# A change to a kernel

A Trainium2 kernel in raw Bass. Each change is traced through the code before it is run; then its result is given, and at the end why.

## The inputs

From the reference program:

~~~python
D_MODEL = 1024
BATCH = 1
SEQ = 1024
DEPTH = 1
N_HEADS_ATTN = 8
N_KV_GROUPS = 2
HEADS_PER_GROUP = N_HEADS_ATTN // N_KV_GROUPS
HEAD_DIM = 64
ATTN_WIDTH = N_HEADS_ATTN * HEAD_DIM
KV_WIDTH = N_KV_GROUPS * HEAD_DIM
CMP_BLOCK = 32
CMP_STRIDE = 16
CMP_HIDDEN = 2 * HEAD_DIM
SEL_BLOCK = 64
N_SEL = 16
WINDOW = 512
SEL_QCHUNK = 32
WIN_QBLOCK = 128
ROPE_THETA = 10000.0
FORCE_SCORE = 1.0e4
MASK_VALUE = -1.0e30
SSM_WIDTH = 256
SSM_GROUP = 16
SSM_GROUPS = SSM_WIDTH // SSM_GROUP
SSM_STATE = 64
DT_MIN = 0.001
DT_MAX = 0.1
NORM_EPS = 1e-6
N_BRANCHES = 2
IN_SPLITS = (ATTN_WIDTH, 6 * KV_WIDTH, 3 * N_HEADS_ATTN, ATTN_WIDTH,
             SSM_WIDTH, SSM_WIDTH, N_BRANCHES * D_MODEL)
IN_WIDTH = sum(IN_SPLITS)
IN_OFFSETS = tuple(int(v) for v in np.cumsum(IN_SPLITS)[:-1])
kernel_name = "hybrid_nsa_s5_gated_block"
~~~

The reference program's inputs, by name, type and shape:

~~~text
x: float32 [1, 1024, 1024]
c: float32 [1, 1024]
w_ada: float32 [1, 1024, 3072]
b_ada: float32 [1, 3072]
norm_gain: float32 [1, 1024]
w_in: float32 [1, 1024, 4376]
pe_cmp_k: float32 [1, 32, 64]
w_cmp_k1: float32 [1, 2048, 128]
b_cmp_k1: float32 [1, 128]
w_cmp_k2: float32 [1, 128, 64]
pe_cmp_v: float32 [1, 32, 64]
w_cmp_v1: float32 [1, 2048, 128]
b_cmp_v1: float32 [1, 128]
w_cmp_v2: float32 [1, 128, 64]
lam_re: float32 [1, 16, 64]
lam_im: float32 [1, 16, 64]
log_dt: float32 [1, 16]
b_re: float32 [1, 16, 64, 16]
b_im: float32 [1, 16, 64, 16]
c_re: float32 [1, 16, 16, 64]
c_im: float32 [1, 16, 16, 64]
d_skip: float32 [1, 256]
w_glu: float32 [1, 256, 512]
w_proj_attn: float32 [1, 512, 1024]
w_proj_ssm: float32 [1, 256, 1024]
w_out: float32 [1, 1024, 1024]
final_gain: float32 [1024]
~~~

## The kernel

This version passes the check below. Parts that the changes do not touch are left out, as marked.

~~~python
import math
import numpy as np
import concourse.bass as bass
from concourse import mybir
P = 128
SEQ = 1024
D_MODEL = 1024
KT = D_MODEL // P
ST = SEQ // P
HALF = 512
NC_HALF = SEQ // HALF
HEADS, GROUPS, HD = 8, 2, 64
# ... lines 13 to 22 left out
SG, SC, SS = 16, 16, 64
SW = SG * SC
SSM_T = SG // 2
CH = 8
NCH = SEQ // CH
# ... lines 28 to 37 left out
U_, ZS_, Q0_, Q1_, KC_, Z0_, KS_, KW_, Z1_ = range(9)
CW = 280
R_H = 16544
R_K = R_H + 65536
R_V = R_K + 32768
R_Q = R_V + 8448
R_Z = R_Q + 16384
# ... lines 45 to 47 left out
def shape_tables():
# ... lines 49 to 53 left out
    rope = np.concatenate([cos, cos, -sin, sin], axis=1)
# ... lines 55 to 68 left out
class Chain:
    def __init__(self, eng, sem):
        self.eng, self.sem, self.n = eng, sem, 0
    def mark(self, ins):
        self.n += 1
        ins.then_inc(self.sem, 1)
    def wait(self):
        self.eng.wait_ge(self.sem, self.n)
    def link(self, ins):
        self.mark(ins)
        self.wait()
def head_units():
# ... lines 81 to 87 left out
    for c in range(NC_HALF):
        order = range(4) if c == 0 else (3, 0, 1, 2, 4, 5, 6, 7)
        for j in order:
            q0, q1 = max(P * j, HALF * c), min(P * (j + WIN_TILES + 1), HALF * (c + 1))
            last = j + WIN_TILES
            units.append((2, c, j, q0, q1, P * j >= HALF * c, HALF * c <= P * last < HALF * (c + 1)))
    return units
LAG = 3
# ... lines 96 to 106 stand in the diff
    nu = len(units)
    plan = opening_plan()
    last_of = {}
    for u, t in enumerate(units):
# ... lines 111 to 114 left out
    for e in range(total + LAG + 4):
# ... lines 116 to 136 left out
        if more and u in (18, 19):
            parts += [[("MC", h + 1, 2 * (u - 18)), ("MC", h + 1, 2 * (u - 18) + 1)]]
# ... lines 139 to 145 stand in the diff
        n += step[0] == "MM" or (step[0] == "MQ" and step[1] > 0) or (step[0] == "ND" and step[2] == 3)
        b7_after[step] = n
    return units, plan, b7_after
def build(nc, x, c, w_ada, b_ada, norm_gain, w_in, pe_cmp_k, w_cmp_k1, b_cmp_k1, w_cmp_k2,
# ... lines 150 to 152 left out
    F, R, B = mybir.dt.float32, mybir.dt.float32r, mybir.dt.bfloat16
    ALU, ACT, AX = mybir.AluOpType, mybir.ActivationFunctionType, mybir.AxisListType
    def at(name, shape, dt, offset):
        return nc.alloc_sbuf_tensor_at(name, shape, dt, offset=offset)
# ... lines 157 to 167 left out
    qa = at("qa", [P, 4, ST, P], F, R_Q)
# ... lines 169 to 194 left out
    rope = const("rope", [P, ST, 2, HD], F)
    rt1 = const("rt1", [P, 256], F)
    rt2 = const("rt2", [P, 256], F)
    kcat = [const(f"kcat{s}", [P, GROUPS, 2, HD], R) for s in range(2)]
# ... lines 199 to 239 left out
    cp = [at(f"cp{r}", [P, SSM_T, 9, SC], F, R_K + 4608 * r) for r in range(2)]
    gt = [at(f"gt{r}", [P, SSM_T, P], F, R_K + 9216 + 4096 * r) for r in range(2)]
    toep = at("toep", [P, SG, P], F, R_K + 17408)
    b_r = at("b_r", [P, SSM_T, NCH], F, R_K + 25600)
    gs = [at(f"gs{r}", [P, SSM_T, CH, SC], F, R_K + 17408 + 4096 * r) for r in range(2)]
    klag = at("klag", [SC, SG, CH * SC], F, R_Z)
    b_i = at("b_i", [P, SSM_T, NCH], F, R_Z)
    zi = at("zi", [P, SSM_T, NCH], F, R_Z + 4096)
    zr = at("zr", [P, SSM_T, NCH], F, R_K + 9216)
    ur = at("ur", [P, 2, CH, NCH], F, R_Q)
    ut = at("ut", [P, SG, NCH], F, R_Z + 8192)
    ecos = at("ecos", [P, SSM_T, NCH], F, R_V)
    esin = at("esin", [P, SSM_T, NCH], F, R_V + 4096)
    etmp = at("etmp", [P, SSM_T, NCH], F, R_Q + 8192)
# ... lines 254 to 262 stand in the diff
    w2 = [at(f"w2_{r}", [P, HD], F, R_V + 5632 + 1024 + 256 * r) for r in range(2)]
    w2d = at("w2d", [P, 2, HD], F, R_V + 5632 + 1536)
    pec = [at(f"pec{r}", [P, PAIRS], F, R_V + 5632 + 2048 + 64 * r) for r in range(2)]
    b1c = [at(f"b1c{r}", [P, 1], F, R_V + 5632 + 2176 + 32 * r) for r in range(2)]
# ... lines 267 to 307 left out
    bank = [nc.alloc_psum_tensor(f"bank{i}", [P, HALF], F) for i in range(2)]
# ... lines 309 to 312 left out
    bank = [b[:, :] for b in bank]
# ... lines 314 to 319 left out
    units, plan, b7_after = attention_plan()
    NU = len(units)
# ... lines 322 to 331 left out
    s_unit = sem("s_unit")
    s_evd, s_eva = sem("s_evd"), sem("s_eva")
    s_tr, s_trf = sem("s_tr"), sem("s_trf")
# ... lines 335 to 337 left out
    def once(name):
        if name not in s_one:
            s_one[name] = sem("s_" + name)
        return s_one[name]
# ... lines 342 to 350 stand in the diff
        return [slice(0, HALF), slice(HALF, SEQ)] if k == 0 else [slice(0, SEQ)]
    def read_count(table, n):
        return sum(1 for w, _ in unit_list[:n] if table[w])
    def unit_bank(n):
        w, i = unit_list[n]
        if w == U_:
            return bank[i]
# ... lines 358 to 368 stand in the diff
    ud = nc.dram_tensor("ud", (SW, CH, NCH), F, kind="Internal").ap()
    with nc.Block() as block:
        @block.sync
        def _(sp):
# ... lines 373 to 393 left out
            for w in range(len(CHUNKS)):
                if w == Z1_:
                    sp.wait_ge(s_unit, unit_no[(KS_, ST - 1)] + 1)
# ... lines 397 to 401 left out
                if w == Q0_:
                    for ct_ in range(2):
                        sp.wait_ge(s_eva, 2 * (ct_ + 1))
                        sp.dma_start(ud[P * ct_:P * ct_ + P], ur[:, ct_, :, :]).then_inc(once("uw"), 16)
                    sp.wait_ge(once("uw"), 32)
                    for j in range(CH):
                        sp.dma_start(ut[SC * j:SC * j + SC, :, :], ud.rearrange("(g c) j n -> j c g n", c=SC)[j])\
                          .then_inc(once("ut"), 16)
                if w == Q1_:
                    sp.wait_ge(once("lags"), 1)
# ... lines 412 to 418 stand in the diff
                    sp.wait_ge(once("gluo"), 4)
                    for r, (a, b, pe) in enumerate(((w_cmp_k1, w_cmp_k2, pe_cmp_k),
# ... lines 421 to 423 left out
                    sp.wait_ge(s_tr, first["kc"] + 8)
# ... lines 425 to 474 left out
        def _(pool):
            ch = Chain(pool, s_ch_p)
            def tt(o, a, b, op):
                return nc.gpsimd.tensor_tensor(o, a, b, op)
# ... lines 479 to 545 left out
            for r, (a, b, op) in enumerate(((0, 1, ALU.subtract), (1, 0, ALU.add))):
                ch.link(tt(gs[r][:, :, :, :], pw_rev(4), bb4(a), ALU.mult))
                ch.link(tt(gtmp, pw_rev(5), bb4(b), ALU.mult))
                tt(gs[r][:, :, :, :], gs[r][:, :, :, :], gtmp, op).then_inc(once("gs"), 1)
                pool.wait_ge(once("gs"), r + 1)
# ... lines 551 to 563 left out
            nc.gpsimd.tensor_scalar(cp[1][:, :, :, :], cp[1][:, :, :, :], -1.0, None, ALU.mult)\
                .then_inc(once("cp"), 1)
# ... lines 566 to 573 left out
            pool.wait_ge(s_tr, first["gt"] + 4)
            ch.link(nc.gpsimd.memset(toep[:, :, :], 0.0))
            pool.wait_ge(s_trf, first["klag"] + 4)
# ... lines 577 to 579 left out
            tt(klag[:, :, 0:SC], klag[:, :, 0:SC], dtmp[:, :, :], ALU.add).then_inc(once("lags"), 1)
            pool.wait_ge(once("lags"), 1)
            pool.wait_ge(once("efn"), 2)
            ch.link(tt(ecos[:, :, :], ecos[:, :, :], ecos[:, :, :], ALU.mult))
            nc.gpsimd.tensor_scalar(ecos[:, :, :], ecos[:, :, :], -2.0, 1.0, ALU.mult, ALU.add)\
                .then_inc(once("ecos"), 1)
            def split_w(w):
# ... lines 587 to 593 stand in the diff
                pool.wait_ge(once("glusig"), n + 1)
                v = so[:, nb, cc * HALF:(cc + 1) * HALF]
                tt(v, v, sg[:, :], ALU.mult).then_inc(once("glugate"), 1)
            split_w(6)
            pool.wait_ge(once("cmpdone"), GROUPS)
# ... lines 599 to 605 left out
            for step in [("PQ", 0)] + plan:
# ... lines 607 to 625 left out
                elif step[0] == "ND" and step[2] == 3 and step[1] % 6 >= 2:
# ... lines 627 to 635 left out
                    dst = qa[:, h // 2, 4 * cc:4 * cc + 4, HD * (h % 2):HD * (h % 2) + HD]
                    tt(dst, dst, otmp[:, :, :], ALU.add).then_inc(once("norm"), 1)
# ... lines 638 to 643 left out
            for n in range(2 * KT):
                k, hf = divmod(n, 2)
                dst = gacc[:, HALF * hf:HALF * hf + HALF]
# ... lines 647 to 661 left out
        def _(act):
            ch = Chain(act, s_ch_a)
            def a(o, i, fn=ACT.Copy, **kw):
                return nc.scalar.activation(o, i, fn, **kw)
# ... lines 666 to 693 left out
            def split_w(w):
                n = CHUNKS[w][1]
                act.wait_ge(s_raw, 16 * (w + 1))
                if w >= 2:
                    act.wait_ge(s_unit, unit_no[(w - 1, 0)])
                a(w_parts(w)[0][:, :, 0:n], w_raw(w)[:, :, 0:n]).then_inc(s_whi, 1)
# ... lines 700 to 706 left out
            def fill(n):
                act.wait_ge(s_tr, n + 1)
                return bank[n % 2]
# ... lines 710 to 714 left out
            for i in range(UU):
                ct_, cc = divmod(i, 2)
                act.wait_ge(s_unit, UU)
                if i == 0:
                    act.wait_ge(s_hlo, NH)
                a(ur[:, ct_, :, 64 * cc:64 * cc + 64], unit_bank(i).rearrange("p (n j) -> p j n", j=CH))\
                    .then_inc(s_eva, 1)
            split_w(2)
            for i in range(4):
                nb, cc = divmod(i, 2)
                n = unit_no[(ZS_, i)]
                act.wait_ge(s_unit, n + 1)
# ... lines 727 to 742 stand in the diff
            for q in range(4):
                r, th = divmod(q, 2)
                bk = fill(first["bu"] + q)
                dst = (b_r, b_i)[r]
                if q == 2:
# ... lines 748 to 754 stand in the diff
                    act.wait_ge(once("rot"), 1)
# ... lines 756 to 767 stand in the diff
                n = unit_no[(KC_, i)]
                act.wait_ge(s_evd, read_count(reads_d, n + 1))
                if i >= 4:
# ... lines 771 to 795 stand in the diff
                act.wait_ge(s_unit, n + 1)
# ... lines 797 to 803 stand in the diff
                act.wait_ge(once("hbias"), r + 1)
                a(hid[r][:, :], bank[r][:, 0:GROUPS * NCMP], ACT.Gelu_apprx_tanh, bias=hb[:, r:r + 1])\
                    .then_inc(once("hidev"), 1)
            def key_high(m):
                bk = fill(key_fill(m))
                b, i = divmod(m, ST)
                a(k1[b][:, :, P * i:P * i + P], bk[:, 0:2 * P].rearrange("p (g s) -> p g s", g=GROUPS))\
                    .then_inc(once("k1"), 1)
            def attention_step(step):
                if step[0] == "Z" and step[3] < KT:
                    return
                elif step[0] == "Z":
                    n = unit_no[(Z1_, step[1])]
                    act.wait_ge(s_unit, n + 1)
                    a(zs[:, step[1], 256:512], unit_bank(n)[:, 0:256], ACT.Silu).then_inc(s_eva, 1)
                elif step[0] == "KT":
                    key_high(step[1])
                elif step[0] == "GS":
                    act.wait_ge(s_evd, read_count(reads_d, unit_no[(KS_, 0)]))
                    a(gates[:, :, :], gates[:, :, :], ACT.Sigmoid).then_inc(once("gates"), 1)
                elif step[0] == "PQ":
                    h = step[1]
                    if h == 0:
                        act.wait_ge(s_unit, unit_no[(Z1_, 0)])
                        act.wait_ge(once("qrot"), 2 * ST)
                    if h == 1:
                        act.wait_ge(s_tr, first["q"] + 2)
# ... lines 831 to 836 left out
                elif step[0] == "MQ" and step[1] == 0:
                    hf = step[2]
                    bk = fill(first["q"] + hf)
                    act.wait_ge(s_trf, first["q"] + hf)
                    a(q1[0][:, hf * HALF:(hf + 1) * HALF], bk).then_inc(s_trf, 1)
# ... lines 842 to 849 left out
                elif step[0] == "S":
                    e = step[1]
                    br, cc, j, lo, hi_, dg, bd = units[e % NU]
# ... lines 853 to 855 left out
                    a(pt[e % NPT][:, 0:hi_ - lo], bank[e % 2][:, 0:hi_ - lo], ACT.Exp).then_inc(once("exp"), 1)
                    a(phi[e % NPT][:, 0:hi_ - lo], bank[e % 2][:, 0:hi_ - lo], ACT.Exp).then_inc(once("exp"), 1)
# ... lines 858 to 866 left out
            for m in range(2 * ST):
                if m == ST + 4:
                    split_w(Z1_)
                act.wait_ge(once("krot"), m + 1)
                if m >= 2:
# ... lines 872 to 879 stand in the diff
            def split_d(n):
# ... lines 881 to 897 left out
            for nb in range(KT):
                for kind in range(2):
                    for cc in range(NC_HALF):
# ... lines 901 to 904 left out
                        a(dsig[:, :], bank[2 * (m % 4)], ACT.Sigmoid).then_inc(once("dsig"), 1)
# ... lines 906 to 927 left out
        def _(dve):
            ch = Chain(dve, s_ch_d)
            V = nc.vector
            def tt(o, a, b, op):
                return V.tensor_tensor(o, a, b, op)
# ... lines 933 to 969 left out
            def split_w(w):
                n = CHUNKS[w][1]
                dve.wait_ge(s_whi, w + 1)
                hi, lo = w_parts(w)
                tt(lo[:, :, 0:n], w_raw(w)[:, :, 0:n], f(hi[:, :, 0:n]), ALU.subtract).then_inc(s_wlo, 1)
# ... lines 975 to 981 left out
            split_w(1)
            dve.wait_ge(s_small, 16 * 5)
            V.tensor_copy(maskb[:, :, :], mload[:, :, :]).then_inc(s_masks, 1)
# ... lines 985 to 990 stand in the diff
                a1 = rt1[:, 0:width].rearrange("p (h a d) -> p h a d", h=hn, a=2)
                a2 = rt2[:, 0:width].rearrange("p (h a d) -> p h a d", h=hn, a=2)
                shp = [P, hn, 2, HD // 2]
                cv = rope[:, i, 0, :].rearrange("p (a d) -> p a d", a=2).unsqueeze(1).to_broadcast(shp)
                sv = rope[:, i, 1, :].rearrange("p (a d) -> p a d", a=2).unsqueeze(1).to_broadcast(shp)
                ch.mark(tt(a1, v, cv, ALU.mult))
                ins = tt(a2, v[:, :, ::-1, :], sv, ALU.mult)
                if last_read:
# ... lines 999 to 1028 stand in the diff
                yield ch.link(V.memset(b_i[:, :, 0:1], 0.0))
                yield ch.link(tt(zR, bR, eC, ALU.mult))
                yield ch.link(tt(zI, bI, eS, ALU.mult))
                yield ch.link(tt(zR, zR, zI, ALU.add))
                yield ch.link(tt(zI, bR, eS, ALU.mult))
                yield ch.link(tt(bI, bI, eC, ALU.mult))
                yield ch.link(tt(bI, bI, zI, ALU.subtract))
                for t in range(SSM_T):
                    d0 = sm[:, 4, t:t + 1].to_broadcast([P, NCH])
                    ch.mark(V.tensor_tensor_scan(b_r[:, t, :], d0, zr[:, t, :], 0.0, ALU.mult, ALU.add))
                    yield ch.mark(V.tensor_tensor_scan(zi[:, t, :], d0, b_i[:, t, :], 0.0, ALU.mult, ALU.add))
                ch.wait()
                yield ch.link(tt(zR, bR, eC, ALU.mult))
                yield ch.link(tt(bI, zI, eS, ALU.mult))
                yield ch.link(tt(zR, zR, bI, ALU.subtract))
# ... lines 1044 to 1058 stand in the diff
                    dve.wait_ge(once("qrot"), 2 * ST)
                rotate(unit_bank(n), i, P)
                dve.wait_ge(s_evd, read_count(reads_d, n + 1))
                if i >= 4:
                    dve.wait_ge(s_tr, first["kc"] + 4)
                shp = [P, GROUPS, 2, HD]
                ch.wait()
                tt(catc[i % 4][:, 0, :, :, :],
# ... lines 1067 to 1093 stand in the diff
                    dve.wait_ge(once("cmpw"), 16 * 8)
                    dve.wait_ge(once("kcat"), ST)
                    dve.wait_ge(s_tr, first["kc"] + 8)
                else:
                    dve.wait_ge(once("pesum"), n)
                ms = slice(half * PAIRS // 2, (half + 1) * PAIRS // 2)
# ... lines 1100 to 1113 stand in the diff
            V.tensor_copy(w2d[:, :, :], w2[0][:, :].unsqueeze(1).to_broadcast([P, 2, HD])).then_inc(once("w2d"), 1)
            def compressed_keys_values():
                ch.mark(V.memset(f(k1c[:, :, :]), 0.0))
# ... lines 1117 to 1136 left out
                ch.wait()
# ... lines 1138 to 1145 left out
                dve.wait_ge(once("exp"), 2 * e + 2)
                tt(plo[e % NPT][:, 0:n], w[:, 0:n], f(wh[:, 0:n]), ALU.subtract).then_inc(once("plo"), 1)
# ... lines 1148 to 1155 stand in the diff
                    if h >= 1:
                        dve.wait_ge(once("mt"), 2 * h)
                    v = qa[:, h // 2, :, HD * (h % 2):HD * (h % 2) + HD]
# ... lines 1159 to 1165 left out
                elif step[0] == "MX":
                    _, h, i = step
# ... lines 1168 to 1171 left out
                elif step[0] == "MW":
                    _, h, i = step
# ... lines 1174 to 1179 left out
                elif step[0] == "MC":
                    _, h, part = step
# ... lines 1182 to 1194 left out
                elif step[0] == "ND":
                    _, n, part = step
# ... lines 1197 to 1211 left out
                    else:
                        dve.wait_ge(once("wrow"), n + 1)
                        wb = wrow[:, :].unsqueeze(2).to_broadcast([P, 4, HD])
                        if br == 0:
                            dst = qa[:, h // 2, 4 * cc:4 * cc + 4, HD * (h % 2):HD * (h % 2) + HD]
                        else:
                            dst = otmp[:, :, :]
                            if 4 * h + r - 2 >= 1:
                                dve.wait_ge(once("norm"), 4 * h + r - 2)
                        tt(dst, o3[:, :, 0:HD], wb, ALU.mult).then_inc(once("b7"), 1)
            split_w(KW_)
            def key_rows(m):
                b, i = divmod(m, ST)
                fl = key_fill(m)
                dve.wait_ge(s_tr, fl + 1)
                dve.wait_ge(once("k1"), m + 1)
                V.tensor_copy(k2[b][0:HD, :, P * i:P * i + P],
                              bank[fl % 2][0:HD, 0:2 * P].rearrange("p (g s) -> p g s", g=GROUPS))\
                    .then_inc(s_trf, 1)
            for m in range(2 * ST):
# ... lines 1232 to 1235 left out
                dve.wait_ge(s_unit, n + 1)
# ... lines 1237 to 1244 left out
                tt(rt1[:, 0:P], rt1[:, 0:P], rt2[:, 0:P], ALU.add).then_inc(once("krot"), 1)
                tt(vlo[b][:, i, :, :], vsrc, f(vhi[b][:, i, :, 0:HD]), ALU.subtract).then_inc(s_evd, 1)
                dve.wait_ge(once("krot"), m + 1)
                dve.wait_ge(once("khi"), m + 1)
# ... lines 1249 to 1256 stand in the diff
                attention_step(step)
            def split_d(n):
# ... lines 1259 to 1277 left out
            for nb in range(KT):
                for kind in range(2):
                    for cc in range(NC_HALF):
# ... lines 1281 to 1283 left out
                        dst = mt[:, nb, cc * HALF:(cc + 1) * HALF]
                        if kind == 0:
                            tt(dst, bank[2 * (m % 4) + 1], dsig[:, :], ALU.mult).then_inc(once("dmul"), 1)
                        else:
                            tt(dtm[:, :], bank[2 * (m % 4) + 1], dsig[:, :], ALU.mult).then_inc(once("dmul"), 1)
                            dve.wait_ge(once("dmul"), m + 1)
                            tt(dst, dst, dtm[:, :], ALU.add).then_inc(once("merged"), 1)
# ... lines 1291 to 1330 left out
        def _(pe):
            T = nc.tensor
            def mm(o, l, r, start, stop, **kw):
                return T.matmul(o, l, r, start=start, stop=stop, **kw)
            def tr(o, i, rows=P):
                return T.transpose(o, i, ident[0:rows, 0:rows])
# ... lines 1337 to 1387 left out
            def fill_free(n):
                if n >= 2:
                    pe.wait_ge(s_trf, n - 1)
# ... lines 1391 to 1402 left out
            ins.then_inc(s_unit, UU)
            def project(w, tiles=range(ST)):
                pe.wait_ge(s_whi, w + 1)
                pe.wait_ge(s_wlo, w + 1)
                wh, wl = w_parts(w)
                for i in tiles:
                    n = unit_no[(w, i)]
                    bank_free(n)
                    if w == ZS_:
                        nb, cc = divmod(i, 2)
                        cs, ts = slice(P * nb, P * nb + P), slice(cc * HALF, (cc + 1) * HALF)
                        ins = three(unit_bank(n), [(wh[:, k, cs], wl[:, k, cs], ht_hi[:, k, ts], ht_lo[:, k, ts])
                                                   for k in range(KT)])
                    else:
                        width, ts = CHUNKS[w][1], slice(P * i, P * i + P)
                        ins = three(unit_bank(n)[:, 0:width],
                                    [(ht_hi[:, k, ts], ht_lo[:, k, ts], wh[:, k, 0:width], wl[:, k, 0:width])
                                     for k in range(KT)])
                    ins.then_inc(s_unit, 1)
            def project_last(i, k0, k1_):
                n = unit_no[(Z1_, i)]
                if i == 0:
                    pe.wait_ge(s_whi, Z1_ + 1)
                    pe.wait_ge(s_wlo, Z1_ + 1)
                    pe.wait_ge(s_evd, read_count(reads_d, unit_no[(KW_, 6)] + 1))
                elif i == 1:
                    pe.wait_ge(once("cmpdone"), GROUPS)
                elif i == 3:
                    fill_free(first["q"] + 3)
                else:
                    pe.wait_ge(s_eva, read_count(reads_a, n - 1))
                ts = slice(P * i, P * i + P)
                ins = three(unit_bank(n)[:, 0:256],
                            [(ht_hi[:, k, ts], ht_lo[:, k, ts], z1hi[:, k, :], z1lo[:, k, :])
                             for k in range(k0, k1_)], k0 == 0, k1_ == KT)
# ... lines 1438 to 1455 stand in the diff
                fill_free(n)
                s = slice(SS * gp, SS * gp + SS)
                for m in range(4):
                    t = 4 * th + m
                    for r in range(2):
# ... lines 1461 to 1466 stand in the diff
                n = first["bu"] + q
                fill_free(n)
                for m in range(4):
                    t = 4 * th + m
                    for gp in range(2):
                        ins = mm(bank[n % 2][SS * gp:SS * gp + SS, P * m:P * m + P],
# ... lines 1473 to 1530 stand in the diff
                o = bank[r][:, 0:GROUPS * NCMP].rearrange("p (g n) -> p g n", g=GROUPS)
                for m in range(PAIRS):
                    ins = mm(o, w1[r][:, m, :], t2[:, r, :, 2 * m:2 * m + CMP_STRIDE * (NCMP - 1) + 1:CMP_STRIDE],
# ... lines 1534 to 1556 left out
            def attention_step(step):
# ... lines 1558 to 1580 left out
                elif step[0] == "MX":
                    _, h, i = step
# ... lines 1583 to 1599 left out
                elif step[0] == "MW":
                    _, h, i = step
# ... lines 1602 to 1629 left out
                elif step[0] == "S":
# ... lines 1631 to 1633 left out
                    br, cc, j, lo, hi_, dg, bd = units[u]
# ... lines 1635 to 1652 left out
                elif step[0] == "V":
# ... lines 1654 to 1656 left out
                    br, cc, j, lo, hi_, dg, bd = units[u]
# ... lines 1658 to 1685 left out
            def key_transposes(m):
                n = key_fill(m)
                pe.wait_ge(once("klo"), m + 1)
                if m < 2:
                    pe.wait_ge(once("hidev"), 2)
                else:
                    fill_free(n)
                for g in range(GROUPS):
                    ins = tr(bank[n % 2][:, P * g:P * g + P],
                             f(kcat[m % 2][:, g, :, :]).rearrange("p a d -> p (a d)"))
# ... lines 1696 to 1703 stand in the diff
                if step == ("N", 6 * HEADS - 1):
                    pe.wait_ge(once("mwr"), ST * HEADS)
# ... lines 1706 to 1792 left out
~~~

## The check

Each version is built for the chip and then run in the instruction-level simulator with its race detector on. The run must end, and the outputs must be finite and agree with the reference within bounds. A version can fail by a data race, a semaphore race, a deadlock, NaN or inf, wrong values, a read of memory that it has not written, or a refusal by the build. The simulator fills memory that was never written with NaN and refuses most reads of bytes that still belong to an earlier tile.

## Change 1, to the kernel above

~~~diff
--- before.py
+++ after.py
@@ -96,11 +96,12 @@
 def opening_plan():
     def pair(i):
         return [("MX", 0, i), ("MW", 0, i)]
-    plan = [("Z", 0, 0, KT), ("KT", 2 * ST - 1), ("MQ", 0, 0), ("MQ", 0, 1), ("Z", 1, 0, KT)]
+    plan = [("GS",), ("Z", 0, 0, KT), ("KT", 2 * ST - 2), ("KT", 2 * ST - 1), ("PL", 0), ("MQ", 0, 0), ("MQ", 0, 1),
+            ("PQ", 1), ("Z", 1, 0, KT)]
     for i in range(ST):
         plan += pair(i) + [("Z", 2 + i // 2, 4 * (i % 2), 4 * (i % 2) + 4)]
     plan += [("MC", 0, p) for p in range(4)]
-    plan += [("Z", 6, 0, KT), ("MM", 0, 0), ("Z", 7, 0, KT), ("MM", 0, 1), ("GS",), ("PQ", 1)]
+    plan += [("Z", 6, 0, KT), ("MM", 0, 0), ("Z", 7, 0, KT), ("MM", 0, 1), ("PL", 1)]
     return plan
 def attention_plan():
     units = head_units()
@@ -139,7 +140,7 @@
         for group in zip(*parts):
             plan += group
         if more and u == 21 and h + 2 < HEADS:
-            plan.append(("PQ", h + 2))
+            plan += [("PQ", h + 2), ("PL", h + 2)]
     assert pending[-1][0] + 1 < total + LAG + 4 and len(pending) == 6 * HEADS
     b7_after, n = {}, 0
     for step in plan:
@@ -254,9 +255,9 @@
     etmp2 = at("etmp2", [P, SSM_T, NCH], F, R_Q + 12288)
     ytok = at("ytok", [P, CH, SW], F, R_V)
     yt = at("yt", [P, 2, SEQ], F, R_Z)
-    wglu = at("wglu", [P, 2, 512], F, R_K + 13312)
+    wglu = at("wglu", [P, 2, 512], F, R_K + 25600)
     sg = at("sg", [P, HALF], F, R_K + 29696)
-    catc = [at(f"catc{s}", [P, 2, GROUPS, 2, HD], F, R_V + 2048 * s) for s in range(4)]
+    catc = [at(f"catc{s}", [P, 2, GROUPS, 2, HD], F, R_Z + 8192 + 2048 * s) for s in range(4)]
     t2 = at("t2", [P, 2, GROUPS, SEQ], F, R_K)
     w1 = [at(f"w1_{r}", [P, PAIRS, CMP_HIDDEN], F, R_K + 16384 + 8192 * r) for r in range(2)]
     hid = [at(f"hid{r}", [P, GROUPS * NCMP], F, R_V + 5632 + 512 * r) for r in range(2)]
@@ -342,9 +343,9 @@
     UU = 4
     unit_list = [(w, i) for w in range(9) for i in range(4 if w in (U_, ZS_) else ST)]
     unit_no = {u: n for n, u in enumerate(unit_list)}
-    reads_d = {U_: False, ZS_: False, Q0_: True, Q1_: True, KC_: True, Z0_: True, Z1_: False,
+    reads_d = {U_: False, ZS_: False, Q0_: False, Q1_: False, KC_: True, Z0_: True, Z1_: False,
                KS_: True, KW_: True}
-    reads_a = {U_: True, ZS_: True, Q0_: False, Q1_: False, KC_: True, Z0_: True, Z1_: True,
+    reads_a = {U_: True, ZS_: True, Q0_: True, Q1_: True, KC_: True, Z0_: True, Z1_: True,
                KS_: False, KW_: False}
     NH = KT + 1
     def h_parts(k):
@@ -358,11 +359,16 @@
         if w == Z1_:
             return bank[(6, 3, 6, 1, 6, 1, 6, 1)[i]]
         return bank[4 + (n - UU) % 4]
-    FILLS = (["gt"] * 4 + ["klag"] * 4 + ["bu"] * 4 + ["y"] * 4 + ["yt"] * 4
+    FILLS = (["klag"] * 4 + ["gt"] * 4 + ["bu"] * 4 + ["y"] * 4 + ["yt"] * 4
              + ["kc"] * 8 + ["ks"] * 8 + ["kw"] * 8 + ["q"] * 2)
     first = {}
     for n, name in enumerate(FILLS):
         first.setdefault(name, n)
+    KC_ORDER = [("P", KC_, 0), ("P", KC_, 1), ("y",), ("P", KC_, 2), ("yt", 0), ("yt", 1), ("P", KC_, 3),
+                ("yt", 2), ("yt", 3), ("P", KC_, 4), ("kc", 0), ("kc", 1), ("glu", 0), ("kc", 2), ("kc", 3),
+                ("P", KC_, 5), ("glu", 1), ("P", KC_, 6), ("glu", 2), ("P", KC_, 7), ("glu", 3),
+                ("P", Z0_, 0), ("kc", 4), ("kc", 5), ("P", Z0_, 1), ("kc", 6), ("kc", 7)]
+    KC_ORDER += [("P", Z0_, i) for i in range(2, ST)]
     def key_fill(m):
         return first["ks"] + m if m < ST else first["kw"] + m - ST
     C_RE, C_IM = c_re[0], c_im[0]
@@ -412,7 +418,8 @@
                     for i in range(CH):
                         sp.dma_start(toep[SC * i:SC * i + SC, :, SC * i:CH * SC], klag[:, :, 0:(CH - i) * SC])\
                           .then_inc(once("toep"), 16)
-                    sp.wait_ge(s_tr, first["bu"] + 4)
+                if w == Z0_:
+                    sp.wait_ge(once("rot"), 1)
                     sp.dma_start(wglu[:, :, :], w_glu[0].rearrange("(k p) n -> p k n", p=P))\
                       .then_inc(once("wglu"), 16)
                 if w == KS_:
@@ -587,7 +594,6 @@
                 n = CHUNKS[w][1]
                 pool.wait_ge(s_whi, w + 1)
                 tt(wlo[w % 2][:, :, 0:n], wraw[:, :, 0:n], f(whi[w % 2][:, :, 0:n]), ALU.subtract).then_inc(s_wlo, 1)
-            split_w(4)
             split_w(5)
             for n in range(4):
                 nb, cc = divmod(n, 2)
@@ -727,16 +733,26 @@
                 if i == 0:
                     act.wait_ge(s_masks, 3)
                 a(so[:, nb, cc * HALF:(cc + 1) * HALF], unit_bank(n), ACT.Silu).then_inc(s_eva, 1)
+            def query_tile(w, i):
+                n = unit_no[(w, i)]
+                act.wait_ge(s_unit, n + 1)
+                a(qa[:, 2 * (w - Q0_):2 * (w - Q0_) + 2, i, :], unit_bank(n)[:, 0:256].rearrange("p (b d) -> p b d", b=2))\
+                    .then_inc(s_eva, 1)
             split_w(Q1_)
-            for q in range(4):
-                r, th = divmod(q, 2)
-                bk = fill(first["gt"] + q)
-                a(gt[r][:, 4 * th:4 * th + 4, :], bk.rearrange("p (t s) -> p t s", t=4)).then_inc(s_trf, 1)
+            act.wait_ge(once("uw"), 32)
+            for i in range(6):
+                query_tile(Q0_, i)
             kl = klag[:, :, :].rearrange("p (t g) s -> p g t s", g=2)
             for q in range(4):
                 gp, th = divmod(q, 2)
                 bk = fill(first["klag"] + q)
                 a(kl[:, gp, 4 * th:4 * th + 4, :], bk[0:SC, :].rearrange("p (t s) -> p t s", t=4)).then_inc(s_trf, 1)
+            for q in range(4):
+                r, th = divmod(q, 2)
+                bk = fill(first["gt"] + q)
+                a(gt[r][:, 4 * th:4 * th + 4, :], bk.rearrange("p (t s) -> p t s", t=4)).then_inc(s_trf, 1)
+            for i in range(6, ST):
+                query_tile(Q0_, i)
             act.wait_ge(once("eang"), 1)
             a(ecos[:, :, :], etmp[:, :, :], ACT.Sin, scale=SIN_2PI / 2).then_inc(once("efn"), 1)
             a(esin[:, :, :], etmp[:, :, :], ACT.Sin, scale=SIN_2PI).then_inc(once("efn"), 1)
@@ -748,7 +764,11 @@
                     act.wait_ge(once("toep"), 16 * CH)
                 a(dst[:, 4 * th:4 * th + 4, 1:NCH], bk.rearrange("p (t s) -> p t s", t=4)[:, :, 0:NCH - 1])\
                     .then_inc(s_trf, 1)
-            split_w(4)
+            split_w(KC_)
+            act.wait_ge(once("efn"), 2)
+            for i in range(ST):
+                query_tile(Q1_, i)
+            split_w(Z0_)
             for q in range(4):
                 bk = fill(first["y"] + q)
                 if q == 0:
@@ -756,12 +776,9 @@
                 gp, th = divmod(q, 2)
                 yv = ytok[:, :, :].rearrange("p j (t g c) -> p g t j c", g=2, c=SC)
                 a(yv[:, gp, 4 * th:4 * th + 4, :, :], bk.rearrange("p (t j c) -> p t j c", t=4, c=SC)).then_inc(s_trf, 1)
-            split_w(5)
-            for q in range(4):
+            def gelu_rows(q):
                 ctile, jh = divmod(q, 2)
                 bk = fill(first["yt"] + q)
-                if q == 0:
-                    act.wait_ge(s_trf, first["y"] + 4)
                 a(yt[:, ctile, :].rearrange("p (n j) -> p j n", j=CH)[:, 4 * jh:4 * jh + 4, :],
                   bk.rearrange("p (j n) -> p j n", j=4), ACT.Gelu_apprx_tanh).then_inc(s_trf, 1)
             def kc_values(i):
@@ -771,25 +788,17 @@
                     act.wait_ge(s_tr, first["kc"] + 4)
                 src = unit_bank(n)[:, P:2 * P].rearrange("p (g d) -> p g d", g=GROUPS)
                 a(catc[i % 4][:, 1, :, :, :], src.unsqueeze(2).to_broadcast([P, GROUPS, 2, HD])).then_inc(s_eva, 1)
-            def token_rows(hf):
-                for q in range(4):
-                    bk = fill(first["kc"] + 4 * hf + q)
-                    r, g = divmod(q, 2)
-                    a(t2[0:HD, r, g, hf * HALF:(hf + 1) * HALF], bk[0:HD, :]).then_inc(once("t2a"), 1)
-            for i in range(4):
-                kc_values(i)
-            for n in range(4):
+            def token_rows(m):
+                hf, q = divmod(m, 4)
+                bk = fill(first["kc"] + m)
+                r, g = divmod(q, 2)
+                a(t2[0:HD, r, g, hf * HALF:(hf + 1) * HALF], bk[0:HD, :]).then_inc(once("t2a"), 1)
+            def glu_gate(n):
                 act.wait_ge(once("glu"), 2 * n + 1)
                 if n >= 1:
                     act.wait_ge(once("glugate"), n)
-                a(sg[:, :], bank[0], ACT.Sigmoid).then_inc(once("glusig"), 1)
-            act.wait_ge(once("gluo"), 4)
-            token_rows(0)
-            for i in range(4, ST):
-                kc_values(i)
-            for i in range(ST):
-                if i == 3:
-                    token_rows(1)
+                a(sg[:, :], bank[2], ACT.Sigmoid).then_inc(once("glusig"), 1)
+            def z_tile(i):
                 if i == 5:
                     split_w(KS_)
                 n = unit_no[(Z0_, i)]
@@ -797,7 +806,22 @@
                 act.wait_ge(s_evd, read_count(reads_d, n + 1))
                 if i == 0:
                     act.wait_ge(once("gluo"), 4)
+                if i == 4:
+                    act.wait_ge(s_tr, first["kc"] + 8)
                 a(zs[:, i, 0:256], unit_bank(n)[:, NGATE:NGATE + 256], ACT.Silu).then_inc(s_eva, 1)
+            for step in KC_ORDER:
+                if step[0] == "P" and step[1] == KC_:
+                    kc_values(step[2])
+                elif step[0] == "yt":
+                    gelu_rows(step[1])
+                elif step[0] == "glu":
+                    glu_gate(step[1])
+                elif step[0] == "kc":
+                    token_rows(step[1])
+                elif step[0] == "P":
+                    z_tile(step[2])
+            for i in range(4):
+                kc_values(i)
             split_w(KW_)
             for r in range(2):
                 act.wait_ge(once("hid"), r + 1)
@@ -872,8 +896,8 @@
                     act.wait_ge(s_tr, key_fill(m - 2) + 1)
                 a(kcat[m % 2][:, :, 0, :], rt1[:, 0:P].rearrange("p (g d) -> p g d", g=GROUPS))\
                     .then_inc(once("khi"), 1)
-                if m >= 1:
-                    key_high(m - 1)
+                if m >= 2:
+                    key_high(m - 2)
             attention_step(("PQ", 0))
             for step in plan:
                 attention_step(step)
@@ -985,6 +1009,7 @@
             V.tensor_copy(cmpq[:, :, :], cqload[:, :, :]).then_inc(s_masks, 1)
             V.tensor_copy(cmpt[:, :], ctload[:, :]).then_inc(s_masks, 1)
             split_w(2)
+            split_w(Q1_)
             def rotate(src, i, width, last_read=True):
                 hn = width // HD
                 v = src[:, 0:width].rearrange("p (h a d) -> p h a d", h=hn, a=2)
@@ -999,30 +1024,21 @@
                     ins.then_inc(s_evd, 1)
                 else:
                     ch.mark(ins)
-            def q_chunk(w, between=iter(())):
-                for _ in range(8):
-                    next(between, None)
-                for i in range(ST):
-                    n = unit_no[(w, i)]
-                    if w == Q0_ and i == 2:
-                        split_w(Q1_)
-                    dve.wait_ge(s_unit, n + 1)
-                    if w == Q0_ and i == 0:
-                        dve.wait_ge(once("uw"), 32)
-                    if w == Q1_ and i == 0:
-                        dve.wait_ge(once("efn"), 2)
-                    if (w, i) != (Q0_, 0):
-                        dve.wait_ge(once("qrot"), ST * (w - Q0_) + i)
-                    rotate(unit_bank(n), i, 256)
-                    dve.wait_ge(s_evd, read_count(reads_d, n + 1))
-                    dst = qa[:, 2 * (w - Q0_):2 * (w - Q0_) + 2, i, :]
-                    ch.wait()
-                    tt(dst, rt1[:, :].rearrange("p (b d) -> p b d", b=2), rt2[:, :].rearrange("p (b d) -> p b d", b=2),
-                       ALU.add).then_inc(once("qrot"), 1)
-                    for _ in range(4):
-                        next(between, None)
-                for _ in between:
-                    pass
+            def rotate_queries(b, tiles):
+                t0 = tiles.start
+                dve.wait_ge(s_eva, read_count(reads_a, unit_no[(Q0_ + b // 2, tiles.stop - 1)] + 1))
+                for h in range(2):
+                    v = qa[:, b, tiles, HD * h:HD * h + HD].rearrange("p i (a d) -> p i a d", a=2)
+                    a1 = rt1[:, :].rearrange("p (i a d) -> p i a d", i=4, a=2)
+                    a2 = rt2[:, :].rearrange("p (i a d) -> p i a d", i=4, a=2)
+                    cv = rope[:, tiles, 0, :].rearrange("p i (a d) -> p i a d", a=2)
+                    sv = rope[:, tiles, 1, :].rearrange("p i (a d) -> p i a d", a=2)
+                    n = 4 * b + 2 * (t0 // 4) + h
+                    if n >= 1:
+                        dve.wait_ge(once("qrot"), n)
+                    ch.mark(tt(a1, v, cv, ALU.mult))
+                    ch.link(tt(a2, v[:, :, ::-1, :], sv, ALU.mult))
+                    tt(v, a1, a2, ALU.add).then_inc(once("qrot"), 1)
             def states():
                 bR, bI, zR, zI, eC, eS = (t[:, :, :] for t in (b_r, b_i, zr, zi, ecos, esin))
                 yield ch.mark(V.memset(b_r[:, :, 0:1], 0.0))
@@ -1044,15 +1060,22 @@
                 yield ch.link(tt(bI, bR, eS, ALU.mult))
                 yield ch.link(tt(zI, zI, eC, ALU.mult))
                 yield tt(zI, zI, bI, ALU.add).then_inc(once("rot"), 1)
-            q_chunk(Q0_)
+            for b in range(2):
+                for hf in range(2):
+                    rotate_queries(b, slice(4 * hf, 4 * hf + 4))
             dve.wait_ge(s_trf, first["bu"] + 4)
             dve.wait_ge(once("ecos"), 1)
-            q_chunk(Q1_, states())
+            for n, _ in enumerate(states()):
+                if n == 6:
+                    split_w(KC_)
+            for b in range(2, 4):
+                for hf in range(2):
+                    rotate_queries(b, slice(4 * hf, 4 * hf + 4))
             def kc_keys(i):
                 n = unit_no[(KC_, i)]
                 dve.wait_ge(s_unit, n + 1)
                 if i == 0:
-                    dve.wait_ge(s_trf, first["yt"] + 4)
+                    dve.wait_ge(s_tr, first["y"] + 4)
                 if i >= 1:
                     dve.wait_ge(once("kcat"), i)
                 else:
@@ -1067,27 +1090,22 @@
                    rt1[:, 0:P].rearrange("p (g d) -> p g d", g=GROUPS).unsqueeze(2).to_broadcast(shp),
                    rt2[:, 0:P].rearrange("p (g d) -> p g d", g=GROUPS).unsqueeze(2).to_broadcast(shp),
                    ALU.add).then_inc(once("kcat"), 1)
-            def next_rows(hf):
-                for q in range(4):
-                    fl = first["kc"] + 4 * hf + q
-                    r, g = divmod(q, 2)
-                    dve.wait_ge(s_tr, fl + 1)
-                    dve.wait_ge(once("t2a"), 4 * hf + q + 1)
-                    lo = hf * HALF
-                    s0 = 1 if hf == 0 else 0
-                    V.tensor_copy(t2[HD:P, r, g, lo + s0 - 1:lo + HALF - 1], bank[fl % 2][HD:P, s0:HALF])\
-                        .then_inc(s_trf, 1)
-            for i in range(4):
-                kc_keys(i)
-            for n in range(4):
+            def next_rows(m):
+                hf, q = divmod(m, 4)
+                fl = first["kc"] + m
+                r, g = divmod(q, 2)
+                dve.wait_ge(s_tr, fl + 1)
+                dve.wait_ge(once("t2a"), m + 1)
+                lo = hf * HALF
+                s0 = 1 if hf == 0 else 0
+                V.tensor_copy(t2[HD:P, r, g, lo + s0 - 1:lo + HALF - 1], bank[fl % 2][HD:P, s0:HALF])\
+                    .then_inc(s_trf, 1)
+            def glu_product(n):
                 nb, cc = divmod(n, 2)
                 dve.wait_ge(once("glu"), 2 * n + 2)
                 dve.wait_ge(once("glugate"), n + 1)
                 v = so[:, nb, cc * HALF:(cc + 1) * HALF]
-                tt(v, bank[1], v, ALU.mult).then_inc(once("gluo"), 1)
-            next_rows(0)
-            for i in range(4, ST):
-                kc_keys(i)
+                tt(v, bank[3], v, ALU.mult).then_inc(once("gluo"), 1)
             def position_sums(n):
                 r, half = divmod(n, 2)
                 if n == 0:
@@ -1100,14 +1118,21 @@
                 ch.link(tt(pprod[:, :, :], w1[r][:, ms, :].rearrange("p m n -> p n m"),
                            pec[r][:, ms].unsqueeze(1).to_broadcast([P, CMP_HIDDEN, PAIRS // 2]), ALU.mult))
                 V.tensor_reduce(psum_[r][half], pprod[:, :, :], AX.X, ALU.add).then_inc(once("pesum"), 1)
-            for i in range(ST):
-                if i == 3:
-                    next_rows(1)
+            def gate_columns(i):
                 n = unit_no[(Z0_, i)]
                 dve.wait_ge(s_unit, n + 1)
                 V.tensor_copy(gates[:, i, :], unit_bank(n)[:, 0:NGATE]).then_inc(s_evd, 1)
                 if i >= 4:
                     position_sums(i - 4)
+            for step in KC_ORDER:
+                if step[0] == "P" and step[1] == KC_:
+                    kc_keys(step[2])
+                elif step[0] == "glu":
+                    glu_product(step[1])
+                elif step[0] == "kc":
+                    next_rows(step[1])
+                elif step[0] == "P":
+                    gate_columns(step[2])
             for r in range(2):
                 dve.wait_ge(once("pe"), 2)
                 tt(hb[:, r:r + 1], bank[2][:, r:r + 1], b1c[r][:, :], ALU.add).then_inc(once("hbias"), 1)
@@ -1148,8 +1173,7 @@
             def attention_step(step):
                 if step[0] == "KT":
                     key_rows(step[1])
-                    attention_step(("PQ", 0))
-                elif step[0] == "PQ":
+                elif step[0] == "PL":
                     h = step[1]
                     dve.wait_ge(once("qhi"), h + 1)
                     dve.wait_ge(once("qrot"), 2 * ST)
@@ -1249,8 +1273,8 @@
                 kc_ = kcat[m % 2]
                 tt(kc_[:, :, 1, :], rt1[:, 0:P].rearrange("p (g d) -> p g d", g=GROUPS),
                    f(kc_[:, :, 0, :]), ALU.subtract).then_inc(once("klo"), 1)
-                if m >= 1:
-                    key_rows(m - 1)
+                if m >= 2:
+                    key_rows(m - 2)
                 if m == 2:
                     compressed_keys_values()
             for step in plan:
@@ -1438,18 +1462,9 @@
                 if k1_ == KT:
                     ins.then_inc(s_unit, 1)
             project(ZS_, range(4))
-            project(Q0_)
-            pe.wait_ge(once("gs"), 2)
+            project(Q0_, range(6))
+            pe.wait_ge(once("cp"), 1)
             pe.wait_ge(s_eva, UU)
-            for q in range(4):
-                r, th = divmod(q, 2)
-                n = first["gt"] + q
-                fill_free(n)
-                for t in range(4):
-                    ins = tr(bank[n % 2][:, P * t:P * t + P],
-                             gs[r][:, 4 * th + t, :, :].rearrange("p j c -> p (j c)"))
-                ins.then_inc(s_tr, 1)
-            pe.wait_ge(once("cp"), 1)
             for q in range(4):
                 gp, th = divmod(q, 2)
                 n = first["klag"] + q
@@ -1461,6 +1476,16 @@
                         ins = mm(bank[n % 2][0:SC, P * m:P * m + P], bbar[r][s, t, :],
                                  cp[r][s, t, 0:CH, :].rearrange("p j c -> p (j c)"), r == 0, r == 1)
                 ins.then_inc(s_tr, 1)
+            pe.wait_ge(once("gs"), 2)
+            for q in range(4):
+                r, th = divmod(q, 2)
+                n = first["gt"] + q
+                fill_free(n)
+                for t in range(4):
+                    ins = tr(bank[n % 2][:, P * t:P * t + P],
+                             gs[r][:, 4 * th + t, :, :].rearrange("p j c -> p (j c)"))
+                ins.then_inc(s_tr, 1)
+            project(Q0_, range(6, ST))
             pe.wait_ge(once("ut"), 16 * CH)
             for q in range(4):
                 r, th = divmod(q, 2)
@@ -1473,58 +1498,68 @@
                                  gt[r][:, t, SS * gp:SS * gp + SS], ut[:, 2 * t + gp, :], True, True)
                 ins.then_inc(s_tr, 1)
             project(Q1_)
-            pe.wait_ge(once("rot"), 1)
-            pe.wait_ge(once("toep"), 16 * CH)
-            for q in range(4):
-                n = first["y"] + q
-                fill_free(n)
-                gp, th = divmod(q, 2)
-                s = slice(SS * gp, SS * gp + SS)
-                for m in range(4):
-                    t = 4 * th + m
-                    g = 2 * t + gp
-                    o = bank[n % 2][:, P * m:P * m + P]
-                    for r, st in enumerate((zr, zi)):
-                        mm(o, st[s, t, :], cp[r][s, t, 1:9, :].rearrange("p j c -> p (j c)"), r == 0, False)
-                    ins = mm(o, ut[:, g, :], toep[:, g, :], False, True)
-                ins.then_inc(s_tr, 1)
-            project(KC_, range(4))
-            pe.wait_ge(s_trf, first["y"] + 4)
-            for q in range(4):
+            def lag_outputs():
+                pe.wait_ge(once("rot"), 1)
+                pe.wait_ge(once("toep"), 16 * CH)
+                for q in range(4):
+                    n = first["y"] + q
+                    fill_free(n)
+                    gp, th = divmod(q, 2)
+                    s = slice(SS * gp, SS * gp + SS)
+                    for m in range(4):
+                        t = 4 * th + m
+                        g = 2 * t + gp
+                        o = bank[n % 2][:, P * m:P * m + P]
+                        for r, st in enumerate((zr, zi)):
+                            mm(o, st[s, t, :], cp[r][s, t, 1:9, :].rearrange("p j c -> p (j c)"), r == 0, False)
+                        ins = mm(o, ut[:, g, :], toep[:, g, :], False, True)
+                    ins.then_inc(s_tr, 1)
+            def lag_transposes(q):
                 ctile, jh = divmod(q, 2)
                 n = first["yt"] + q
+                if q == 0:
+                    pe.wait_ge(s_trf, first["y"] + 4)
                 fill_free(n)
                 for m in range(4):
                     ins = tr(bank[n % 2][:, P * m:P * m + P], ytok[:, 4 * jh + m, P * ctile:P * ctile + P])
                 ins.then_inc(s_tr, 1)
-            project(KC_, range(4, ST))
-            pe.wait_ge(once("wglu"), 16)
-            pe.wait_ge(s_trf, first["yt"] + 4)
-            for n in range(4):
+            def glu(n):
                 nb, cc = divmod(n, 2)
+                if n == 0:
+                    pe.wait_ge(once("wglu"), 16)
+                    pe.wait_ge(s_trf, first["yt"] + 4)
                 for part in range(2):
                     if n >= 1:
                         pe.wait_ge(once("glusig" if part == 0 else "gluo"), n)
                     col = P * (nb + 2 * (1 - part))
                     for k in range(2):
-                        ins = mm(bank[part], wglu[:, k, col:col + P], yt[:, k, cc * HALF:(cc + 1) * HALF],
+                        ins = mm(bank[2 + part], wglu[:, k, col:col + P], yt[:, k, cc * HALF:(cc + 1) * HALF],
                                  k == 0, k == 1)
                     ins.then_inc(once("glu"), 1)
+            def token_transposes(m):
+                hf, q = divmod(m, 4)
+                n = first["kc"] + m
+                if q == 0:
+                    pe.wait_ge(once("kcat"), 4 * (hf + 1))
+                    pe.wait_ge(s_eva, read_count(reads_a, unit_no[(KC_, 4 * hf + 3)] + 1))
+                fill_free(n)
+                r, g = divmod(q, 2)
+                for t in range(4):
+                    ins = tr(bank[n % 2][:, P * t:P * t + P],
+                             catc[t][:, r, g, :, :].rearrange("p a d -> p (a d)"))
+                ins.then_inc(s_tr, 1)
+            for step in KC_ORDER:
+                if step[0] == "P":
+                    project(step[1], range(step[2], step[2] + 1))
+                elif step[0] == "y":
+                    lag_outputs()
+                elif step[0] == "yt":
+                    lag_transposes(step[1])
+                elif step[0] == "glu":
+                    glu(step[1])
+                else:
+                    token_transposes(step[1])
             pe.wait_ge(once("gluo"), 4)
-            pe.wait_ge(once("glusig"), 4)
-            for hf in range(2):
-                pe.wait_ge(once("kcat"), 4 * (hf + 1))
-                pe.wait_ge(s_eva, read_count(reads_a, unit_no[(KC_, 4 * hf + 3)] + 1))
-                for q in range(4):
-                    r, g = divmod(q, 2)
-                    n = first["kc"] + 4 * hf + q
-                    if 4 * hf + q >= 2:
-                        fill_free(n)
-                    for m in range(4):
-                        ins = tr(bank[n % 2][:, P * m:P * m + P],
-                                 catc[m][:, r, g, :, :].rearrange("p a d -> p (a d)"))
-                    ins.then_inc(s_tr, 1)
-                project(Z0_, range(3) if hf == 0 else range(3, ST))
             pe.wait_ge(once("cmpw"), 16 * 8)
             pe.wait_ge(s_trf, first["kc"] + 8)
             for r in range(2):
@@ -1696,8 +1731,8 @@
                 ins.then_inc(s_tr, 1)
             for m in range(2 * ST):
                 project((KS_, KW_)[m // ST], range(m % ST, m % ST + 1))
-                if m >= 1:
-                    key_transposes(m - 1)
+                if m >= 2:
+                    key_transposes(m - 2)
                 if m == 2:
                     compressed_keys_values()
             for step in plan:
~~~

### Trace

1. Hunks in order.
   - `opening_plan`: "GS" and `("PQ", 1)` move forward. "PL" steps and `("KT", 2*ST-2)` are added.
   - `attention_plan`: `("PL", h+2)` follows `("PQ", h+2)`.
   - Addresses: `wglu` to R_K+25600, `catc` to R_Z+8192.
   - Tables: Q0_ and Q1_ leave `reads_d` and enter `reads_a`. `FILLS` swaps klag and gt. `KC_ORDER` is new.
   - SP: the `wglu` load moves under Z0_ and waits on `rot`.
   - Pool: `split_w(4)` goes.
   - ACT: `query_tile`, klag before gt, per-step functions run over `KC_ORDER`, sigmoid from bank[2], then a loop `for i in range(4): kc_values(i)`, and key lag 2.
   - DVE: `split_w(Q1_)` earlier, `rotate_queries` in place in `qa`, `split_w(KC_)` inside `states`, per-step functions, product from bank[3], PL, key lag 2.
   - PE: Q0 split 6/2, klag before gt, `KC_ORDER` driver, GLU in banks 2 and 3, key lag 2.

2. Unit numbers. `unit_list` gives U 0-3, ZS 4-7, Q0 8-15, Q1 16-23, KC 24-31, Z0 32-39, KS 40-47, KW 48-55, Z1 56-63. `bank[4 + (n - UU) % 4]` puts KC 0 (n=24) in bank 4, KC 1 in 5, KC 2 in 6, KC 3 in 7. KS 0 (n=40) is in bank 4, KS 1 in 5, KS 2 in 6.

3. Does the new `wglu` place collide? It holds 2*512*4 = 4096 B, R_K+25600 to 29696, exactly `b_r`'s bytes. SP waits on `rot` >= 1, the last instruction of `states`. The last readers of `b_r` are linked or waited before it on DVE. `sg` begins at 29696. The later overlap is `w1[1]` (24576 to 32768), and `sp.wait_ge(once("gluo"), 4)` stands before that reload. Closed.

4. Does `catc` at R_Z+8192 to 16384 collide with `ut`, which has the same 8192 B? `ut` is last read by the "y" matmuls. `kc_keys(0)` now has `dve.wait_ge(s_tr, first["y"] + 4)`, before the rotate that increments `s_evd`. ACT's `kc_values(0)` waits `s_evd` at `read_count(reads_d, n + 1)`, so it also follows that. `yt` occupies R_Z to 8192, beside it. No overlap in the first pass.

5. Does raw Q0 in `qa` overwrite live data? `qa[:, 0:2]` is R_Q to 8192, equal to `ur`; ACT has `act.wait_ge(once("uw"), 32)` first. Q1 goes over `etmp` at 8192 onward, after `act.wait_ge(once("efn"), 2)`. `rotate_queries` waits `s_eva` for the last tile, links both multiplies, and then adds into `v`; the next call waits on `qrot` = 4b+2(t0/4)+h. The counts run 0..15, so the total is 16 = 2*ST, which the later waits expect.

6. klag and gt order: FILLS has klag 0-3, gt 4-7, bu 8-11. PE and ACT both run klag, gt, bu. Pool's toep memset over the `gs` bytes waits `s_tr` >= first["gt"]+4 = 8, so the gt transposes have read `gs`. `klag` is finished by `s_trf` >= 4. Orders agree.

7. `s_wlo` now has DVE for chunk 4 and Pool for chunk 5. Could Pool's increment arrive before DVE's? Pool waits `s_whi` >= 6, and ACT's chunk 5 split waits `s_raw`. The raw load's own wait is in left-out SP lines, so this is not decided here.

8. KC_ORDER, first trips. PE: KC 0, KC 1, y, KC 2, yt 0 and so on. ACT evacuates y before the list; that does not need KC values. DVE `kc_keys(0)` waits for y, which PE issues after KC 0 and 1, on separate banks. GLU uses banks 2 and 3, last used by U units 2 and 3, read before `s_eva` reached 4. PE glu 0 waits `wglu` and all four yt fills. The last entries are Z0 2..7. ACT `z_tile(4)` waits s_tr for all kc transposes, which precede Z0 2 on PE. No cycle in the printed lines.

9. The ACT lines after that loop: `for i in range(4): kc_values(i)`. Inside KC_ORDER, `("P", KC_, 0)` through `("P", KC_, 7)` already call `kc_values` for all eight. The second calls run after `z_tile(7)`. Their waits are `s_unit` >= 25..28 and an `s_evd` count for KC units, all long met (`s_unit` is at least 40). So each call at once reads bank 4, 5, 6 or 7, columns 128-255, writes `catc[i][:, 1]`, and increments `s_eva`.

10. Is anything ordering those reads against PE's next writes to the banks? PE runs its hid matmuls and then `project(KS_, 0)`. That waits `s_whi` and `s_wlo` >= 7: `split_w(KS_)` on ACT is in `z_tile(5)`, before the extra calls, and Pool's `split_w(6)` follows it. The body of `bank_free` is left out, but the count it could use for unit 40's predecessor, unit 36, comes from `z_tile(4)`. Even the whole `reads_a` count through unit 39 is U 4 + ZS 4 + Q0 8 + Q1 8 + KC 8 + Z0 8 = 40, reached by `z_tile(7)`. The extra reads bring 41 to 44, which nothing in the table counts for KS.

11. Could the hid stage order it? ACT gives `hidev` after the extra calls in program order, and `key_transposes(m)` for m < 2 waits `hidev` >= 2. But the loop now projects KS 0, 1 and 2 before `key_transposes(0)` at m=2. KS 0, 1 and 2 write banks 4, 5 and 6 with no printed wait on ACT's repeated reads. DVE's KS reads of the same banks await `s_unit` at the printed start of their loop, behind `split_w(KW_)`, which waits for ACT's own `split_w(KW_)` after the repeated reads. A TensorE write and a ScalarE read in one bank and quadrant at once is a `PSUM_COLLISION`, per the Trainium skill's PSUM page.

12. The stray increments reach further. `project_last(2, ...)` has n=58 and waits `s_eva` >= read_count(reads_a, 57) = 40 + 1 = 41, meant to say Z1 0 was read out of bank 6. After the extra calls `s_eva` is already 44, so PE may write Z1 2 into bank 6 while ACT still reads Z1 0 for `zs`. Units i=4 (wait 43) and others are early by the same four. That is a second unordered pair, in a region where no hid wait helps.

13. Values: `catc` is rewritten after its transposes, so those stray writes alone change no output unless other data lives at R_Z+8192 by then; the rest of R_Z is not all printed.

14. Weighing. Address moves and reordered fills close on printed waits. The repeated `kc_values` loop is unordered against KS projections in banks 4 to 6, and then makes the Z1 waits on `s_eva` four too weak. A counter that is too high never blocks a `wait_ge`, so a hang is unlikely, and `s_eva` has ACT alone incrementing it in queue order, so the fault appears as memory access. The forecast is a data race in PSUM, first at banks 4 to 6.

Verdict before the run: it fails with a data race (chance of passing: 4 in 100).

### Result

The version deadlocked.

~~~text
DeadlockException: Deadlock detected!
simulate(): machine quiescent with 37 timeline(s) still parked — deadlock:
  core 0 I-1156: parked on SemWait { wait: SyncWait { sync_type: semaphore, id: 137, ant_name: Some("s_tr"), wait_mode: sem_ge_imm, wait_value: Some(24), wait_reg: None }, receive_overhead_ns: 8 }
  core 0 I-285: parked on SemWait { wait: SyncWait { sync_type: semaphore, id: 149, ant_name: Some("s_gluo"), wait_mode: sem_ge_imm, wait_value: Some(4), wait_reg: None }, receive_overhead_ns: 0 }
  core 0 I-2903: parked on SemWait { wait: SyncWait { sync_type: semaphore, id: 137, ant_name: Some("s_tr"), wait_mode: sem_ge_imm, wait_value: Some(24), wait_reg: None }, receive_overhead_ns: 11 }
  core 0 I-567: parked on SemWait { wait: SyncWait { sync_type: semaphore, id: 184, ant_name: Some("s_glusig"), wait_mode: sem_ge_imm, wait_value: Some(1), wait_reg: None }, receive_overhead_ns: 35 }
[cut]
~~~

## Trying a fix

Two timelines wait for `s_tr` >= 24, which is `first["kc"] + 4` with `first["kc"]` = 20: the wait in `kc_keys(4)` and `kc_values(4)` before `catc[0]` is reused. `KC_ORDER` puts `("P", KC_, 4)` before `("kc", 0)`. PE can issue kc 0 and 1, but kc 2 is fill 22 and `fill_free` wants `s_trf` >= 21, from `next_rows(0)`, which DVE reaches only after `kc_keys(4)`. ACT likewise withholds `token_rows(0)` and `glu_gate(0)`; hence `s_glusig` >= 1 and `s_gluo` >= 4. The remaining lines are cut. Tile 4 must follow kc 3. Dropping the wait would overwrite `catc[0]` unread, so the list is the place. The repeated `kc_values` loop of steps 9 to 12 is removed too.

~~~diff
--- before.py
+++ after.py
@@ -366,5 +366,5 @@
         first.setdefault(name, n)
     KC_ORDER = [("P", KC_, 0), ("P", KC_, 1), ("y",), ("P", KC_, 2), ("yt", 0), ("yt", 1), ("P", KC_, 3),
-                ("yt", 2), ("yt", 3), ("P", KC_, 4), ("kc", 0), ("kc", 1), ("glu", 0), ("kc", 2), ("kc", 3),
+                ("yt", 2), ("yt", 3), ("kc", 0), ("kc", 1), ("glu", 0), ("kc", 2), ("kc", 3), ("P", KC_, 4),
                 ("P", KC_, 5), ("glu", 1), ("P", KC_, 6), ("glu", 2), ("P", KC_, 7), ("glu", 3),
                 ("P", Z0_, 0), ("kc", 4), ("kc", 5), ("P", Z0_, 1), ("kc", 6), ("kc", 7)]
@@ -821,6 +821,4 @@
                 elif step[0] == "P":
                     z_tile(step[2])
-            for i in range(4):
-                kc_values(i)
             split_w(KW_)
             for r in range(2):
~~~

PE now issues kc 0 to 3 with ACT and DVE free to empty each fill, so `s_tr` reaches 24 before `kc_keys(4)` and `kc_values(4)` ask for it. Tiles 4 to 7 still precede kc 4. Without the repeated loop `s_eva` stands at 40 after `z_tile(7)`, as `reads_a` counts. The remaining risk is a race the deadlock hid, in the key pipeline of lag 2 or in left-out waits. A pass is somewhat more likely than not. Chance of passing: 66 in 100.

The patched version passed the check.

The pass confirms that the cycle at tile 4 is gone and that no other fault shows in the check; the patched version was not run on a chip. The patch cures the fault. The try's "Tile 4 must follow kc 3" holds for the writes to `catc[0]`, which the wait itself orders, but not for the entry in the list. Fill 23, the last that the wait counts, needs `s_trf` >= 22, which `next_rows(1)` gives. So by the printed lines an entry after `("kc", 1)` would also break the cycle; that was not run. PE's projection of KC 4 moves only because one list drives all three engines. PE's own parked wait is not among the lines shown; it is read from `fill_free`. Deleting the `kc_values` loop was not tested alone.

## Why change 1 failed

On one queue, a wait must not stand ahead of work that its increment needs. This rule comes from the code.

Before the change, `token_rows(0)` and `next_rows(0)` stood before the loops over `range(4, ST)` on ACT and DVE. PE could project tiles 4 to 7 early, because the readers kept their own order.

The skill pages give ScalarE and VectorE strict FIFO queues, so a chip would hang too.

The trace in hindsight. Step 8 went wrong: it stopped its walk at "KC 2, yt 0 and so on" and concluded "No cycle in the printed lines". It never evaluated `act.wait_ge(s_tr, first["kc"] + 4)`, nor the matching DVE wait, at tile 4. Both were printed. Setting that count against the place of `("P", KC_, 4)` in the list, and reading `fill_free` for the third kc fill, would have shown the cycle. It checked only the +8 wait of `z_tile(4)`.

Step 14's "a hang is unlikely" rested on the surplus increments alone and is false. Its "reordered fills close on printed waits" is false too, and so is its forecast of a data race.

Steps 9 to 12 describe a possible second fault, the repeated `kc_values` loop. Its counts stand: 40 reads through Z0, and 41 required against 44 given. Step 9 is wrong to give `kc_values` a wait on `s_unit`: for tiles 0 to 3 it waits on `s_evd` alone, which DVE increments after its own wait on `s_unit`. Step 12 calls the Z1 pair unordered, but PE's code for the "MQ" steps that stand between the two projections is left out, so the printed lines do not decide it. But ACT stops at the first `kc_values(4)`, so that loop is never reached in the failing run. Whether it races alone was not run, since the patched version deletes it together with the cycle.

To carry over. When engines share a ring of fills, evaluate each buffer-reuse wait at the first index that takes it, and check that the fills it counts can all issue before the readers queued behind that wait run.
